# A change to a kernel

A Trainium2 kernel in raw Bass. Each change is traced through the code before it is run; then its result is given, and at the end why.

## The inputs

From the reference program:

~~~python
D_MODEL = 1024
BATCH = 1
SEQ = 512
DEPTH = 2
D_MIX = D_MODEL
LRU_WIDTH = D_MIX // 4
LRU_BLOCKS = 4
LRU_BLOCK_W = LRU_WIDTH // LRU_BLOCKS
CONV_WIDTH = 4
LRU_C = 8.0
MLA_HEADS = 6
MLA_NOPE = 64
MLA_ROPE = 32
MLA_V = 64
MLA_Q_RANK = 192
MLA_KV_RANK = 128
NSA_HEADS = 6
NSA_KV_HEADS = 2
NSA_GROUP = NSA_HEADS // NSA_KV_HEADS
NSA_HEAD_DIM = 64
NSA_KV = NSA_KV_HEADS * NSA_HEAD_DIM
CMP_LEN = 32
CMP_STRIDE = 16
CMP_HIDDEN = 128
SEL_LEN = 64
SEL_TOPK = 16
WINDOW = 512
FORCE_BONUS = 1.0e3
Q_BLOCK = 128
D_FF = 2816
N_EXPERTS = 8
TOP_K = 2
D_FF_EXPERT = 1408
N_DENSE = (DEPTH + 1) // 2
N_MOE = DEPTH // 2
ROPE_THETA = 10000.0
EPS = 1e-6
NEG_INF = -1.0e30
IN_SPLITS = (LRU_WIDTH, LRU_WIDTH,
             MLA_Q_RANK, MLA_KV_RANK, MLA_ROPE,
             NSA_HEADS * NSA_HEAD_DIM, NSA_KV, NSA_KV, NSA_KV, NSA_KV, NSA_KV, NSA_KV, 3 * NSA_HEADS)
IN_COLS = sum(IN_SPLITS)
kernel_name = 'hymba_style_lru_mla_nsa_moe_block'
~~~

The reference program's inputs, by name, type and shape:

~~~text
x: float32 [1, 512, 1024]
norm_mix: float32 [2, 1024]
w_in: float32 [2, 1024, 2034]
lru_conv_w: float32 [2, 4, 256]
lru_conv_b: float32 [2, 256]
lru_wa: float32 [2, 4, 64, 64]
lru_ba: float32 [2, 256]
lru_wx: float32 [2, 4, 64, 64]
lru_bx: float32 [2, 256]
lru_lambda: float32 [2, 256]
mla_q_norm: float32 [2, 192]
mla_w_uq: float32 [2, 192, 576]
mla_kv_norm: float32 [2, 128]
mla_w_ukv: float32 [2, 128, 768]
nsa_cmp_pos: float32 [2, 2, 32, 64]
nsa_cmp_w1: float32 [2, 2, 2048, 128]
nsa_cmp_w2: float32 [2, 2, 128, 64]
nsa_gate_b: float32 [2, 18]
w_out: float32 [2, 1024, 1024]
norm_ffn: float32 [2, 1024]
ffn_w_gate: float32 [1, 1024, 2816]
ffn_w_up: float32 [1, 1024, 2816]
ffn_w_down: float32 [1, 2816, 1024]
router_w: float32 [1, 1024, 8]
moe_w_gate: float32 [1, 8, 1024, 1408]
moe_w_up: float32 [1, 8, 1024, 1408]
moe_w_down: float32 [1, 8, 1408, 1024]
norm_final: float32 [1024]
~~~

## The kernel

This version passes the check below. Parts that the changes do not touch are left out, as marked.

~~~python
from contextlib import ExitStack
import concourse.bass as bass
from concourse import mybir
ALU = mybir.AluOpType
ACT = mybir.ActivationFunctionType
F32 = mybir.dt.float32
BF16 = mybir.dt.bfloat16
F16 = mybir.dt.float16
I32 = mybir.dt.int32
AX_X = mybir.AxisListType.X
P = 128
T = 512
TT = T // P
DM = 1024
KC = DM // P
DEPTH = 2
# ... lines 17 to 21 left out
NOPE, ROPE, HD = 64, 32, 64
# ... lines 23 to 30 left out
FE = 1408
# ... lines 32 to 48 left out
NF = len(FEAT)
# ... lines 50 to 69 left out
NW = NF + KC
GELU_ROOT = 0.7978845608028654
TANH_DUO, FINISH_DUO = 12, 14
WS, WR = 2, 3
# ... lines 74 to 80 left out
NPP = _at
# ... lines 82 to 87 left out
ITEMS = 2 * TT
# ... lines 89 to 95 left out
def trunk(nc, io, known):
    with ExitStack() as ctx:
# ... lines 98 to 106 left out
        def signal(family, *item, by=1):
            raised[family] = raised.get(family, 0) + by
            raised_to[(family,) + item] = raised[family]
            return sem_of(family), by
        def ready(family, *item):
            return sem_of(family), known[(family,) + item] if known else 1
# ... lines 113 to 119 left out
        ident = sb("ident", P)
        identb = sb("identb", P // 2)[:, :].bitcast(BF16)
        identh = sb("identh", P // 2)[:, :].bitcast(F16)
        lower = sb("lower", P)
        rot64 = sb("rot64", P)
        rot32 = sb("rot32", ROPE)
        ones = sb("ones", P)
        causal = sb("causal", T)
# ... lines 128 to 132 left out
        eps = sb("eps", 1)
        trig = sb("trig", 4 * T)
        cos64, sin64, cos32, sin32 = (trig[:, i * T:(i + 1) * T] for i in range(4))
        pp = sb("pp", DEPTH * NPP)
# ... lines 137 to 148 left out
        wring_hi, wring_lo = (v[:, :].bitcast(F16).rearrange("p (s k m) -> p s k m", s=WR, k=KC)
# ... lines 150 to 211 left out
        sq = room(2 * T).rearrange("p (s t) -> p s t", s=2)
        rms, rstd = room(T), room(T)
        early, early_sq = tmp[:, 2, :], tmp[:, 3, :]
# ... lines 215 to 271 left out
        bank = [ctx.enter_context(nc.psum_tensor(f"bank{i}", [P, T], F32)) for i in range(8)]
        RING = 8
# ... lines 274 to 276 left out
        ring_of = {}
        last_reader = {}
        dense_sems = ("gate_mm", "up_mm", "silu", "product", "act_ready", "down_mm", "y_added", "hi_ready", "lo_ready",
# ... lines 280 to 283 left out
        moe_sems = ("hi_ready", "lo_ready", "up_mm", "down_mm", "silu", "product", "act_ready", "y_out", "turned_mm",
# ... lines 285 to 293 left out
        def par(l, name, i=0, n=1):
            a = l * NPP + PC[name] + i
            return pp[:, a:a + n]
        def roped_tensor(name, c):
            return {"q": qn[:, c, :], "kc": kcT, "ks": ksT, "kw": kwT, "kpe": kpe[NOPE:DQK, :]}[name]
        def feat_index(name, c):
            return [(f[0], f[1]) for f in FEAT].index((name, c))
        still = identb.unsqueeze(1).broadcast_to([P, TT, P])
        def spare(pe, n, b, w, x):
# ... lines 303 to 311 stand in the diff
                for f in range(FC):
                    slot = f % GS
                    pe.wait_ge(D["lo_ready"], e * FC + f + 1)
                    pe.wait_ge(D["product"], e * FC + FC + last_in(2, f) + 1)
                    def gate_or_up(g, k):
                        return product(bank[2 * (f % 2) + g][:, :], gu_hi[:, slot, g, k, :], gu_lo[:, slot, g, k, :],
                                       hh[:, k, :], hl[:, k, :], k == 0, k == KC - 1)
                    if f == 0:
                        for k in range(KC):
                            pe.wait_ge(*ready("hl", 0, "ffn", k))
                            gate_mm = gate_or_up(0, k)
                            if k == KC - 1:
                                gate_mm.then_inc(D["gate_mm"], 1)
                            up_mm = gate_or_up(1, k)
                        up_mm.then_inc(D["up_mm"], 1)
                    else:
                        for k in range(KC):
                            gate_mm = gate_or_up(0, k)
                        gate_mm.then_inc(D["gate_mm"], 1)
                        for k in range(KC):
                            up_mm = gate_or_up(1, k)
                        up_mm.then_inc(D["up_mm"], 1)
                pe.wait_ge(D["wd_lo_ready"], e * FC + 2 * FC)
                pe.wait_ge(D["y_added"], e * KC + KC - 4 + 1)
                spare(pe, 8, bank[4], wd_hi[:, 0, 0:P], wd_hi[:, 0, 0:T])
                pe.wait_ge(D["act_ready"], e * FC + FC)
                for m in range(KC):
                    pe.wait_ge(D["y_added"], e * KC + KC + m - 4 + 1)
                    for f in range(FC):
                        mm = product(bank[4 + m % 4][:, :], wd_hi[:, f, m * P:(m + 1) * P],
                                     wd_lo[:, f, m * P:(m + 1) * P], act_hi[:, f, :], act_lo[:, f, :],
# ... lines 343 to 352 stand in the diff
                for i in range(TT):
                    t = slice(i * P, (i + 1) * P)
                    out = b[:, i * NE:(i + 1) * NE]
                    pe.matmul(out, hh[:, k, t], wrt_hi[:, k, :], start=(k == 0 and i == 0), stop=False,
                              skip_group_check=True)
                    pe.matmul(out, hh[:, k, t], wrt_lo[:, k, :], start=False, stop=False, skip_group_check=True)
                    mm = pe.matmul(out, hl[:, k, t], wrt_hi[:, k, :], start=False, stop=(k == KC - 1),
                                   skip_group_check=True)
                if k == KC - 1:
                    mm.then_inc(*signal("router_mm"))
                for i in range(TT):
                    ring_of[("tok_h", i)] = 4 + i
                    mm = pe.transpose(bank[4 + i][:, :].bitcast(BF16)[:, k * P:(k + 1) * P],
                                      hh[:, k, i * P:(i + 1) * P], identb)
                    if k == KC - 1:
                        mm.then_inc(*signal("tok_h_mm", i))
                if k < KC - 1:
                    spare(pe, 3, beside, identb, still)
            def turn_half(src, family, unit, dtype):
                for i in range(TT):
                    b = take((family, i), (family, i), 4)[:, :].bitcast(dtype)
                    for k in range(KC):
                        mm = pe.transpose(b[:, k * P:(k + 1) * P], src[:, k, i * P:(i + 1) * P], unit)
                    mm.then_inc(*signal(family + "_mm", i))
            b = take(("count",), ("places",), 4)
            spare(pe, 9, b, identb, still)
            pe.wait_ge(*ready("sel"))
            pe.wait_ge(*ready("counters"))
            for j in range(TT):
                mm = pe.matmul(b[:, TT * NE:(TT + 1) * NE], onesb, selb[:, j, :], start=(j == 0), stop=(j == TT - 1))
            for i in range(TT):
                for j in range(i + 1):
                    mm = pe.matmul(b[:, i * NE:(i + 1) * NE], lowerb if j == i else onesb, selb[:, j, :],
                                   start=(j == 0), stop=(j == i))
            mm.then_inc(*signal("count_mm"))
            turn_half(hl, "tok_l", identh, F16)
# ... lines 389 to 422 left out
        def experts_pe(pe, product):
# ... lines 424 to 476 left out
            def up_stream(G):
# ... lines 478 to 481 left out
                pe.wait_ge(M["product"], FC + G - 1)
# ... lines 483 to 531 left out
            with pe.If(over > 0):
                pe.wait_ge(M["gathered"], NE * KC)
                pe.wait_ge(M["product"], FC + NG)
                pe.wait_ge(M["turned"], TURNED[NE])
                pe.wait_ge(M["turned_last"], 1)
                with pe.Fori(1, ROUNDS) as r:
                    with pe.Fori(0, NE) as e:
# ... lines 539 to 549 left out
                        for f in range(FC):
                            pe.wait_ge(M["lo_ready"], n * FC + FC + f + 1)
                            pe.wait_ge(M["product"], n * FC + FC + last_in(2, f) + 1)
# ... lines 553 to 557 left out
                        pe.wait_ge(M["product"], n * FC + 2 * FC)
# ... lines 559 to 570 left out
        def experts_act(act):
# ... lines 572 to 579 left out
            def result(j, cap):
                out, src = results_part(j, cap)
                act.activation(out, src, ACT.Copy, scale=1.0 / (SW * SX)).then_inc(M["y_out"], 1)
            def turned(j, b, cap, by):
                out, src = turned_part(j, b, cap)
                act.copy(out, src).then_inc(M["turned"], by)
# ... lines 586 to 602 left out
            for G in range(NG):
                n, f = divmod(G, FC)
                act.wait_ge(M["up_mm"], G + 1)
                if G >= 2:
                    act.wait_ge(M["product"], FC + G - 1)
# ... lines 608 to 646 left out
            with act.If(over > 0):
                act.wait_ge(M["down_mm"], FC + NG)
                act.wait_ge(M["stored_last"], STORED[NE] - STORED[NE - 1])
                with act.Fori(1, ROUNDS) as r:
                    with act.Fori(0, NE) as e:
# ... lines 652 to 661 left out
                        for f in range(FC):
                            act.wait_ge(M["up_mm"], n * FC + f + 1)
                            act.wait_ge(M["product"], n * FC + FC + last_in(2, f) + 1)
# ... lines 665 to 679 left out
        def experts_dve(dve, places):
# ... lines 681 to 697 left out
            def split_product(b, two, three, cap, n_product, n_split):
                dve.scalar_tensor_tensor(out=eaf[:, two, 0:cap], in0=b[:, cap:2 * cap], scalar=1.0 / SW,
                                         in1=esg[:, two, 0:cap], op0=ALU.mult, op1=ALU.mult).then_inc(M["product"], 1)
                dve.wait_ge(M["product"], n_product)
# ... lines 702 to 794 left out
        def _(pe):
            place = [0]
            def take(job, reader, banks=RING):
                at = place[0] % banks
                place[0] = at + 1
                if at in last_reader:
                    pe.wait_ge(*ready(*last_reader[at]))
                last_reader[at] = reader
                ring_of[job] = at
                return bank[at]
            def emptied(*banks):
                for at in banks:
                    pe.wait_ge(*ready(*last_reader[at]))
            def norm_sum(tag, chunks, rows):
                b = take(("ssq",) + tag, ("rms",) + tag)
                for k in range(chunks):
                    pe.wait_ge(*ready("sq", *tag, k))
# ... lines 812 to 823 stand in the diff
                return pe.matmul(out, w_lo, x_hi, start=False, stop=last)
            pe.sem_inc(D["up_mm"], FC)
            pe.sem_inc(D["down_mm"], KC)
            pe.sem_inc(M["down_mm"], FC)
            pe.wait_ge(*ready("first_consts"))
            for l in range(DEPTH):
                place[0] = 1
# ... lines 831 to 847 stand in the diff
                            name, c, rows, p0 = FEAT[j]
                            J = NW * l + j
                            mm = product(pair[j][p0:p0 + rows, :], wring_hi[:, J % WR, k, 0:rows],
                                         wring_lo[:, J % WR, k, 0:rows], hh[:, k, :], hl[:, k, :], k == 0, k == KC - 1)
                            if k == KC - 1:
                                mm.then_inc(*signal("w_used", J))
                def hidden_beside(step, which):
# ... lines 855 to 857 left out
                    b = take(("hid", l, s), ("hid", l, s))
# ... lines 859 to 866 left out
                def feat(j):
# ... lines 868 to 872 left out
                    b = take(("feat", l, j), ("feat", l, j))
                    J = NW * l + j
                    pe.wait_ge(*ready("w_lo", J))
                    hidden = hidden_beside("feat", j)
                    for k in range(KC):
                        for _ in zip(range(LP // KC), hidden):
                            pass
                        mm = product(b[p0:p0 + rows, :], wring_hi[:, J % WR, k, 0:rows],
                                     wring_lo[:, J % WR, k, 0:rows], hh[:, k, :], hl[:, k, :], k == 0, k == KC - 1)
                    mm.then_inc(*signal("w_used", J))
                def tok(i):
                    if i == 0:
                        pe.wait_ge(*ready("wtok_lo", l))
                    b = take(("tok", l, i), ("tok", l, i))
                    t = slice(i * P, (i + 1) * P)
                    hidden = hidden_beside("tok", i)
                    for k in range(KC):
                        for _ in zip(range(LP // KC), hidden):
                            pass
                        mm = product(b[:, 0:TOKW], hh[:, k, t], hl[:, k, t], wtok_hi[:, k, :], wtok_lo[:, k, :],
                                     k == 0, k == KC - 1)
                    mm.then_inc(*signal("tok_mm", l, i))
                def rope_turn(which):
                    name, c = which
                    src = roped_tensor(name, c)
# ... lines 898 to 900 left out
                    b = take(("rot", l, name, c), ("roped", l, name, c))
                    pe.wait_ge(*(ready("kpe_up", l) if name == "kpe" else ready("feat", l, feat_index(name, c))))
                    if name == "kpe":
                        mm = pe.matmul(b[NOPE:DQK, :], rot32[NOPE:DQK, :], src, start=True, stop=True)
                    else:
                        mm = pe.matmul(b[:, :], rot64[:, :], src, start=True, stop=True)
# ... lines 907 to 909 left out
                def uq(h):
# ... lines 911 to 913 left out
                    b = take(("uq", l, h), ("qrope", l, h))
# ... lines 915 to 999 left out
                def turn(g):
                    u, i = divmod(g, TT)
                    if 0 < g < TT:
                        spare(pe, 2, out_bank[0], identb, still)
                    for ab in range(2):
# ... lines 1005 to 1010 left out
                        for kb in range(i + 1):
                            at = kb if ab == 0 else i - kb
                            mm = pe.transpose(turn_bank[n % 2][:, at * P:(at + 1) * P],
                                              Pt[u % 2][:, ab, OFF[i] + kb * P:OFF[i] + (kb + 1) * P],
                                              ident[:, :])
                        mm.then_inc(*signal("pt_mm", l, n))
                def values(u, kb):
# ... lines 1018 to 1020 left out
                    if opens and kb == 0:
# ... lines 1022 to 1024 left out
                        if before is not None:
                            pe.wait_ge(*ready("mix", l, before))
# ... lines 1027 to 1055 left out
                for m in range(KC):
                    J = NW * l + NF + m
                    b = take(("out", l, m), ("x_mixed", l, m))
                    pe.wait_ge(*ready("w_lo", J))
                    if m == 0:
                        spare(pe, 7, b, wring_hi[:, J % WR, 0, :], wring_hi[:, J % WR, 0:4, :])
                        pe.wait_ge(*ready("mix", l, 4))
                        pe.wait_ge(*ready("lru_out", l, LC - 1))
                    for k in range(KC):
                        mm = product(b[:, :], wring_hi[:, J % WR, k, :], wring_lo[:, J % WR, k, :], mixh[:, k, :],
                                     mixl[:, k, :], k == 0, k == KC - 1)
# ... lines 1067 to 1075 stand in the diff
        def _(act):
            norms = []
            def squares(tag, parts):
                for k, (src, r, wait) in enumerate(parts):
                    if wait is not None:
                        act.wait_ge(*wait)
                    if k >= 2:
                        act.wait_ge(*ready("ssq", *tag, k - 2))
                    act.activation(sq[0:r, k % 2, :], src, ACT.Square).then_inc(*signal("sq", *tag, k))
            def root(tag, parts, width):
                act.wait_ge(*ready("ssq", *tag, parts - 1))
# ... lines 1087 to 1093 stand in the diff
                root(tag, len(parts), width)
            def halves(tag):
                for k in range(KC):
                    act.wait_ge(*ready("hf", *tag, k))
                    act.activation(hh[:, k, :], hf[:, k % 2, :], ACT.Copy,
                                   scale=SX).then_inc(*signal("hh", *tag, k))
            def w_hi(J):
                act.wait_ge(*ready(f"wstage{J % WS}", J))
                if J >= WR:
                    act.wait_ge(*ready("w_used", J - WR))
                act.activation(wring_hi[:, J % WR, :, :], wstage[:, J % WS, :, :], ACT.Copy,
# ... lines 1105 to 1113 left out
            def dense_half(e, ahead):
                for f in range(FC):
                    act.wait_ge(D["gate_mm"], e * FC + f + 1)
                    act.wait_ge(D["product"], e * FC + FC + last_in(2, f) + 1)
                    act.activation(sg[:, f % 2, :], bank[2 * (f % 2)][:, :], ACT.Silu,
                                   scale=1.0 / (SW * SX)).then_inc(D["silu"], 1)
                    if f + LEAD < FC:
                        gu_hi_part(e, f + LEAD)
# ... lines 1122 to 1128 stand in the diff
                if l > 0:
                    for J in range(NW * l, NW * l + WS):
                        w_hi(J)
                act.activation(rms[:, 0:1], eps[:, 0:1], ACT.Sqrt)
                if l == 0:
                    for k in range(KC):
# ... lines 1135 to 1138 left out
                        act.activation(first_sq(k), xT[:, k, :], ACT.Square).then_inc(*signal("sq", l, "mix", k))
                    for J in range(WS):
                        w_hi(J)
                else:
                    squares((l, "mix"), [(xT[:, KC - 1, :], P, x_ready(l, 0))])
                root((l, "mix"), 1, DM)
                halves((l, "mix"))
                for J in range(NW * l + WS, NW * l + WR):
# ... lines 1147 to 1150 left out
                def feat(j):
                    name, c, rows, p0 = FEAT[j]
                    act.wait_ge(*ready("w_used", NW * l + j))
                    b = bank[ring_of[("feat", l, j)]]
# ... lines 1155 to 1161 left out
                    if j < NF - 1:
                        w_hi(NW * l + j + WR)
# ... lines 1164 to 1169 left out
                def tok(i):
                    act.wait_ge(*ready("tok_mm", l, i))
                    act.activation(vtok[:, i, :], bank[ring_of[("tok", l, i)]][:, 0:TOKW], ACT.Copy,
                                   scale=1.0 / (SW * SX)).then_inc(*signal("tok", l, i))
                def latent_squares(which):
# ... lines 1175 to 1177 left out
                    else:
                        act.wait_ge(*ready("feat", l, feat_index("kvdn", 0)))
                        act.wait_ge(*ready("ssq", l, "q", 0))
# ... lines 1181 to 1183 left out
                def uq(h):
                    act.wait_ge(*ready("uq_mm", l, h))
                    act.activation(qh[0:DQK, h, :], bank[ring_of[("uq", l, h)]][0:DQK, :], ACT.Copy,
                                   scale=SCALE_MLA).then_inc(*signal("uq", l, h))
                def uk(j):
                    act.wait_ge(*ready("uk_mm", l, j))
                    b = bank[ring_of[("uk", l, j)]]
# ... lines 1191 to 1193 left out
                def uv(i):
# ... lines 1195 to 1197 left out
                    act.copy(vm[:, i, :], bank[ring_of[("uv", l, i)]][:, 0:HEADS * HD]).then_inc(*signal("uv", l, i))
# ... lines 1199 to 1218 left out
                def lru_gates(c):
# ... lines 1220 to 1222 left out
                    act.activation(sq[:, c, :], bank[ring_of[("lru", l, c, 0)]][:, :], ACT.Sigmoid,
                                   bias=par(l, "ba", c)).then_inc(*signal("lru", l, c, 0))
                    act.wait_ge(*ready("lru_mm", l, c, 1))
                    act.activation([rms, rstd][c], bank[ring_of[("lru", l, c, 1)]][:, :], ACT.Sigmoid,
                                   bias=par(l, "bx", c)).then_inc(*signal("lru", l, c, 1))
# ... lines 1228 to 1238 left out
                def lru_root(_):
                    for c in range(LC):
                        act.wait_ge(*ready("lru_step", "square", l, c))
                        act.activation(tmp[:, 2 + c, :], tmp[:, 2 + c, :],
                                       ACT.Sqrt).then_inc(*signal("lru_root", l, c))
                def turn_cmp(_):
                    for h in range(HEADS):
                        act.wait_ge(*ready("pct_mm", l, h))
                        act.copy(PTc[0:NCMP, h, :],
                                 bank[ring_of[("pct", l, h)]][0:NCMP, :]).then_inc(*signal("pct", l, h))
# ... lines 1249 to 1256 left out
                def exps(g):
# ... lines 1258 to 1261 left out
                    for ab in range(2):
                        n, N, at = 2 * g + ab, (i + 1) * P, 2 * i + ab
                        act.wait_ge(*ready("nmx", l, n))
                        act.activation(Pt[u % 2][:, ab, OFF[i]:OFF[i] + N], score_bank[n % 4][:, 0:N], ACT.Exp,
                                       bias=nmx[:, n % 8:n % 8 + 1], scale=-1.0,
                                       accum_out=ssum[:, u % 2, at:at + 1]).then_inc(*signal("p", l, n))
# ... lines 1268 to 1277 left out
                for g in range(ND + 3):
                    if g < ND:
                        exps(g)
                    if g == 2:
                        w_hi(NW * l + NF - 1 + WR)
# ... lines 1283 to 1286 left out
                for m in range(WR, KC):
                    w_hi(NW * l + NF + m)
# ... lines 1289 to 1295 left out
                act.activation(rms[:, 0:1], eps[:, 0:1], ACT.Sqrt)
                norm_rms((l, "ffn"), [(xT[:, KC - 1, :], P, ready("x_mixed", l, KC - 1))], DM)
                halves((l, "ffn"))
# ... lines 1299 to 1308 left out
                else:
                    for family, tok_, dtype in (("tok_h", tok_h, BF16), ("tok_l", tok_l, F16)):
                        for i in range(TT):
                            act.wait_ge(*ready(family + "_mm", i))
                            act.copy(tok_[:, i, :], bank[ring_of[(family, i)]][:, :].bitcast(dtype)
                                     ).then_inc(*signal(family, i))
                    experts_act(act)
            act.activation(rms_row[:, 0:1], eps[:, 0:1], ACT.Sqrt)
            for i in range(TT):
# ... lines 1318 to 1321 left out
                act.activation(rms_row[:, i:i + 1], total[:, i:i + 1], ACT.Sqrt, bias=eps[:, 0:1],
# ... lines 1323 to 1328 left out
        def _(dve):
            chained = sem("dve_chained")
            chain = [0]
            def link(ins):
                chain[0] += 1
                ins.then_inc(chained, 1)
# ... lines 1335 to 1346 stand in the diff
                if name == "hf":
                    lower_half(tag, KC - 1)
            def lower_half(tag, k):
                dve.wait_ge(*ready("hh", *tag, k))
                dve.scalar_tensor_tensor(out=hl[:, k, :], in0=hf[:, k % 2, :], scalar=SX, in1=hh[:, k, :],
                                         op0=ALU.mult, op1=ALU.subtract).then_inc(*signal("hl", *tag, k))
            def w_remainder(J):
                dve.wait_ge(*ready("w_hi", J))
                dve.scalar_tensor_tensor(out=wring_lo[:, J % WR, :, :], in0=wstage[:, J % WS, :, :], scalar=SW,
                                         in1=wring_hi[:, J % WR, :, :], op0=ALU.mult,
                                         op1=ALU.subtract).then_inc(*signal("w_lo", J))
            def keep(chunk, src, label):
                link(dve.tensor_scalar(mixh[:, chunk, :], src, SX, None, ALU.mult))
                dve.scalar_tensor_tensor(out=mixl[:, chunk, :], in0=src, scalar=SX, in1=mixh[:, chunk, :],
                                         op0=ALU.mult, op1=ALU.subtract).then_inc(*signal(*label))
            def rope(dst, src, rotated, cos, sin, a, b, label):
                link(dve.tensor_tensor(a, src, cos, ALU.mult))
                link(dve.tensor_tensor(b, rotated, sin, ALU.mult))
                if dst.shape != a.shape:
                    a, b = (v.unsqueeze(1).broadcast_to(list(dst.shape)) for v in (a, b))
                dve.tensor_tensor(dst, a, b, ALU.add).then_inc(*signal(*label))
# ... lines 1368 to 1378 left out
            def dense_half(e, ahead):
                for f in range(FC):
# ... lines 1381 to 1384 left out
                    dve.scalar_tensor_tensor(out=af[:, f % 2, :], in0=bank[2 * (f % 2) + 1][:, :],
                                             scalar=1.0 / SW, in1=sg[:, f % 2, :], op0=ALU.mult,
                                             op1=ALU.mult).then_inc(D["product"], 1)
                    dve.wait_ge(D["product"], e * FC + FC + f + 1)
# ... lines 1389 to 1398 left out
                for m in range(KC):
                    if not ahead and m >= KC - WS:
                        w_remainder(NW + m - (KC - WS))
# ... lines 1402 to 1405 left out
            dve.sem_inc(D["product"], FC)
            dve.sem_inc(D["y_added"], KC)
            dve.sem_inc(D["wd_lo_ready"], FC)
            dve.sem_inc(M["product"], FC)
            dve.sem_inc(M["lo_ready"], FC)
            dve.wait_ge(*ready("first_consts"))
            for l in range(DEPTH):
                if l == 0:
                    for k in range(1, KC):
                        dve.wait_ge(*ready("sq", l, "mix", k))
                        if k >= 2:
                            dve.wait_ge(*ready("summed", k - 1))
                        dve.tensor_tensor(early, first_sq(0) if k == 1 else early, first_sq(k),
# ... lines 1419 to 1470 left out
                def rope_step(which):
                    name, c = which
                    src = roped_tensor(name, c)
# ... lines 1474 to 1538 left out
                def cmp_probs(_):
# ... lines 1540 to 1549 left out
                    dve.reciprocal(ginv, gates).then_inc(*signal("ginv", l))
# ... lines 1551 to 1588 left out
                def scale(g):
# ... lines 1590 to 1600 left out
                    dve.reciprocal(r, r).then_inc(*signal("scale", l, g))
                    dve.wait_ge(*ready("scale", l, g))
                def scaled(n):
                    u, at = divmod(n, ITEMS)
# ... lines 1605 to 1629 left out
                for m in range(KC):
                    dve.wait_ge(*ready("w_used", NW * l + NF + m))
# ... lines 1632 to 1655 left out
                else:
# ... lines 1657 to 1675 left out
                    b = bank[ring_of[("count",)]]
# ... lines 1677 to 1680 left out
                    link(dve.tensor_tensor(cmp3, rank.unsqueeze(1).broadcast_to(square),
                                           rank.unsqueeze(2).broadcast_to(square), ALU.is_gt))
                    link(dve.tensor_reduce(rank, cmp3, AX_X, ALU.add))
                    link(dve.tensor_tensor(perm, rank.unsqueeze(1).broadcast_to(square),
                                           index.unsqueeze(2).broadcast_to(square), ALU.is_equal))
                    link(dve.tensor_tensor(cmp3, perm, index.unsqueeze(1).broadcast_to(square), ALU.mult))
                    link(dve.tensor_reduce(load, cmp3, AX_X, ALU.add))
                    dve.tensor_copy(order[:, :], load).then_inc(*signal("order"))
                    def by_rank(out, of_expert):
                        link(dve.tensor_tensor(cmp1, of_expert.unsqueeze(2).broadcast_to(full),
                                               perm.unsqueeze(1).broadcast_to(full), ALU.mult))
# ... lines 1692 to 1697 left out
                    def places():
# ... lines 1699 to 1701 left out
                        link(dve.reciprocal(rsm, rsm))
                        link(dve.tensor_tensor(lg, gate, rsm.unsqueeze(2).broadcast_to([P, TT, NE]), ALU.mult))
# ... lines 1704 to 1712 left out
                        for which, at, out in ((key_first, 0, gate_first), (key_second, TT, gate_second)):
                            link(dve.tensor_tensor(pick, key, which.unsqueeze(2).broadcast_to([P, TT, NE]), ALU.is_equal))
                            link(dve.tensor_tensor(pick, pick, gate, ALU.mult))
                            link(dve.tensor_reduce(out, pick, AX_X, ALU.add))
                            dve.tensor_scalar(row_index[:, at:at + TT], which, -1.0, None,
                                              ALU.add).then_inc(*signal("rows"))
                        link(dve.tensor_tensor(cmp3, count.unsqueeze(1).broadcast_to(square), perm, ALU.mult))
# ... lines 1720 to 1730 left out
            for i in range(TT + 1):
# ... lines 1732 to 1736 left out
                if i >= 1:
# ... lines 1738 to 1740 left out
                    if i == 1:
                        dve.reciprocal(rstd_row[:, 0:1], rms_row[:, 0:1]).then_inc(*signal("row_rstd"))
                        continue
                    link(dve.reciprocal(rstd_row[:, i - 1:i], rms_row[:, i - 1:i]))
                    dve.wait_ge(*ready("second_added", i - 1))
                    dve.scalar_tensor_tensor(out=first_row[i - 1], in0=second_row[i - 1], scalar=rstd_row[:, i - 1:i],
# ... lines 1747 to 1752 stand in the diff
            pool.memset(iota[:, :], 0.0).then_inc(*signal("by_pool", "zeros"))
            pool.wait_ge(*ready("by_pool", "zeros"))
            def early_squares(tag, wait):
                for k in range(KC - 1):
                    pool.wait_ge(*wait(k))
                    if k == 0:
                        pool.tensor_tensor(early, xT[:, k, :], xT[:, k, :], ALU.mult).then_inc(*signal("early", *tag, k))
                        continue
                    if k >= 2:
                        pool.wait_ge(*ready("early", *tag, k - 1))
                    pool.tensor_tensor(early_sq, xT[:, k, :], xT[:, k, :], ALU.mult).then_inc(*signal("early_sq", *tag, k))
                    pool.wait_ge(*ready("early_sq", *tag, k))
                    pool.wait_ge(*ready("early", *tag, k - 1))
                    pool.tensor_tensor(early, early, early_sq, ALU.add).then_inc(*signal("early", *tag, k))
            for l in range(DEPTH):
                if l > 0:
                    early_squares((l, "mix"), lambda k: (D["y_added"], KC * HALVES + k + 1))
                for s, src in enumerate((kcT, vcT)):
# ... lines 1771 to 1775 left out
                    for g in range(2):
                        rows = src[g * HD:(g + 1) * HD, :]
# ... lines 1778 to 1788 left out
                if l == 0:
                    pool.wait_ge(*ready("nmx", l, 0))
                    blank = results_dram.rearrange("(p a) d -> p (a d)", p=P).rearrange("p (a n) -> p a n", n=256)
                    for a in range(0, blank.shape[1], 16):
                        n = min(16, blank.shape[1] - a)
                        pool.dma_start(blank[:, a:a + n, :], iota[:, 0:256].unsqueeze(1).broadcast_to([P, n, 256])
                                       ).then_inc(*signal("blank", by=16))
                pool.wait_ge(*ready("lru_out", l, LC - 1))
                early_squares((l, "ffn"), lambda k: ready("x_mixed", l, k))
                if l == 1:
                    pool.wait_ge(*ready("late_consts"))
                    pool.tensor_copy(lowerb, lower[:, :]).then_inc(*signal("counters"))
                    pool.tensor_copy(onesb, ones[:, :]).then_inc(*signal("counters"))
# ... lines 1802 to 1816 left out
        def _(sp):
            for k in range(0, KC, 2):
                sp.dma_start(xT[:, k:k + 2, :], io["x"][:, k * T:(k + 2) * T].rearrange("p (k t) -> p k t", k=2)
                             ).then_inc(*signal(f"x_loaded{k // 2}", by=16))
            def chunk(J):
                if J >= WS:
                    sp.wait_ge(*ready("w_lo", J - WS))
# ... lines 1824 to 1830 stand in the diff
            for l in range(DEPTH):
                if l > 0:
                    sp.wait_ge(*x_ready(l, 0))
                for J in range(NW * l + WS, NW * (l + 1)):
                    chunk(J)
                    j = J - NW * l
# ... lines 1837 to 1847 left out
                    if j == 8 and l == 1:
                        sp.wait_ge(*ready("blank"))
                        sp.dma_start(iota[:, :], io["iota"]).then_inc(*signal("late_consts", by=16))
                        for name, dst in (("lower", lower), ("tri", tri), ("byrank", byrank)):
                            sp.dma_start(dst[:, :], io[name]).then_inc(*signal("late_consts", by=16))
# ... lines 1853 to 1864 left out
                for J in range(NW * (l + 1), NW * (l + 1) + WS):
# ... lines 1866 to 1871 left out
def tables(np):
    t = {}
    pos = np.arange(T, dtype=np.float32)
    def rope(d, rows, at):
# ... lines 1876 to 1880 left out
        for a in range(at, at + rows, d):
# ... lines 1882 to 1884 left out
    t["cos64"], t["sin64"] = rope(HD, P, 0)
    t["cos32"], t["sin32"] = rope(ROPE, ROPE, NOPE)
    t["sin32"][DQK:UQ] = t["sin32"][NOPE:DQK]
    t["ident"] = np.eye(P, dtype=np.float32)
    r = np.arange(P)
    t["rot64"] = (r[:, None] == (r ^ 32)[None, :]).astype(np.float32)
    t["rot32"] = ((r[:, None] % ROPE) == (np.arange(ROPE) ^ 16)[None, :]).astype(np.float32)
    t["ones"] = np.ones((P, P), np.float32)
# ... lines 1893 to 1896 left out
    t["causal"] = np.zeros((P, T), np.float32)
    t["causal"][:, T - P:] = np.where(r[None, :] <= r[:, None], 0.0, NEG)
# ... lines 1899 to 1906 left out
def kernel(x, norm_mix, w_in, lru_conv_w, lru_conv_b, lru_wa, lru_ba, lru_wx, lru_bx, lru_lambda,
# ... lines 1908 to 1913 left out
    A = np.asarray
# ... lines 1915 to 1919 left out
    pp = np.zeros((P, DEPTH, NPP), np.float32)
# ... lines 1921 to 1940 left out
    for l in range(DEPTH):
        w = w_in[l].reshape(KC, P, -1).transpose(1, 0, 2)
        for j, (name, c, rows, p0) in enumerate(FEAT):
            at = where[name][0] + c * P
# ... lines 1945 to 1975 left out
    dense = [A(v)[0].reshape(DM, 2, FE).transpose(1, 0, 2) for v in (ffn_w_gate, ffn_w_up)]
# ... lines 1977 to 1995 left out
~~~

## The check

Each version is built for the chip and then run in the instruction-level simulator with its race detector on. The run must end, and the outputs must be finite and agree with the reference within bounds. A version can fail by a data race, a semaphore race, a deadlock, NaN or inf, wrong values, a read of memory that it has not written, or a refusal by the build. The simulator fills memory that was never written with NaN and refuses most reads of bytes that still belong to an earlier tile.

## Change 1, to the kernel above

~~~diff
--- before.py
+++ after.py
@@ -303,9 +303,12 @@
             for _ in range(n):
                 pe.matmul(b[:, :].rearrange("p (k n) -> p k n", k=TT) if len(x.shape) == 3 else b[:, :], w, x,
                           start=True, stop=True)
-        def dense(pe, product):
+        rows_bank = {(0, "mix"): 0, (1, "mix"): 0, (0, "ffn"): 6, (1, "ffn"): 3}
+        def dense(pe, product, spread):
             pe.wait_ge(*ready(*last_reader[RING - 1]))
-            spare(pe, 26, bank[RING - 1], identb, still)
+            spare(pe, 4, bank[RING - 1], identb, still)
+            spread((0, "ffn"))
+            spare(pe, 7, bank[RING - 1], identb, still)
             for reader in last_reader.values():
                 pe.wait_ge(*ready(*reader))
             with pe.Fori(0, HALVES) as e:
@@ -343,10 +346,12 @@
                                      f == 0, f == FC - 1)
                     mm.then_inc(D["down_mm"], 1)
             pe.wait_ge(D["y_added"], KC * (HALVES + 1))
-        def route(pe, take, product):
+        def route(pe, take, product, spread):
             b = take(("router",), ("lg",), 4)
             pe.wait_ge(*ready("router_lo"))
-            spare(pe, 26, b, identb, still)
+            spare(pe, 4, b, identb, still)
+            spread((1, "ffn"))
+            spare(pe, 7, b, identb, still)
             beside = bank[(ring_of[("router",)] + 1) % 4]
             for k in range(KC):
                 pe.wait_ge(*ready("hl", 1, "ffn", k))
@@ -812,12 +817,24 @@
                     r = rows[k]
                     pe.matmul(b[:, :], ones[0:r, :], sq[0:r, k % 2, :], start=(k == 0),
                               stop=(k == chunks - 1)).then_inc(*signal("ssq", *tag, k))
+            def token_sums(b, squares_, first):
+                for i in range(TT):
+                    mm = pe.matmul(b[:, i:i + 1], squares_[:, i * P:(i + 1) * P], ones[:, 0:1], start=first and i == 0,
+                                   stop=True, skip_group_check=True)
+                return mm
+            def spread(tag):
+                at = rows_bank[tag]
+                if at in last_reader:
+                    pe.wait_ge(*ready(*last_reader[at]))
+                pe.wait_ge(*ready("rstd", "diagonal", *tag))
+                pe.matmul(bank[at][:, :], ones[:, :], sq[:, 1, :], start=True,
+                          stop=True).then_inc(*signal("ssq", "spread", *tag))
             def norm_sum_late(tag):
                 b = take(("ssq",) + tag, ("rms",) + tag)
                 pe.wait_ge(*ready("early", *tag, KC - 2))
-                pe.matmul(b[:, :], ones[:, :], early, start=True, stop=False)
+                token_sums(b, early, True)
                 pe.wait_ge(*ready("sq", *tag, 0))
-                pe.matmul(b[:, :], ones[:, :], sq[:, 0, :], start=False, stop=True).then_inc(*signal("ssq", *tag, 0))
+                token_sums(b, sq[:, 0, :], False).then_inc(*signal("ssq", *tag, 0))
             def product(out, w_hi, w_lo, x_hi, x_lo, first, last):
                 pe.matmul(out, w_hi, x_hi, start=first, stop=False)
                 pe.matmul(out, w_hi, x_lo, start=False, stop=False)
@@ -831,17 +848,20 @@
                 if l == 0:
                     b = take(("ssq", l, "mix"), ("rms", l, "mix"))
                     pe.wait_ge(*ready("summed", KC - 1))
-                    pe.matmul(b[:, :], ones[:, :], early, start=True, stop=True).then_inc(*signal("ssq", l, "mix", 0))
+                    token_sums(b, early, True).then_inc(*signal("ssq", l, "mix", 0))
                 else:
                     norm_sum_late((l, "mix"))
                 def first_feats():
                     pair = [take(("feat", l, j), ("feat", l, j)) for j in range(2)]
                     if l == 0:
-                        spare(pe, 6, pair[0], ones[:, :], early)
+                        spare(pe, 1, pair[0], ones[:, :], early)
+                    else:
+                        spare(pe, 4, pair[0], wring_hi[:, NW * l % WR, 0, :], wring_hi[:, NW * l % WR, 0:4, :])
+                    spread((l, "mix"))
                     for j in range(2):
                         pe.wait_ge(*ready("w_lo", NW * l + j))
                     if l > 0:
-                        spare(pe, 26, pair[0], wring_hi[:, NW * l % WR, 0, :], wring_hi[:, NW * l % WR, 0:4, :])
+                        spare(pe, 7, pair[0], wring_hi[:, NW * l % WR, 0, :], wring_hi[:, NW * l % WR, 0:4, :])
                     for k in range(KC):
                         pe.wait_ge(*ready("hl", l, "mix", k))
                         for j in range(2):
@@ -1067,9 +1087,9 @@
                     mm.then_inc(*signal("w_used", J))
                 norm_sum_late((l, "ffn"))
                 if l == 0:
-                    dense(pe, product)
+                    dense(pe, product, spread)
                 else:
-                    route(pe, take, product)
+                    route(pe, take, product, spread)
                     pe.wait_ge(*ready("places"))
                     experts_pe(pe, product)
         @block.scalar
@@ -1087,7 +1107,8 @@
                 if norms:
                     act.wait_ge(*ready("rstd", *norms[-1]))
                 norms.append(tag)
-                act.activation(rms[:, :], bank[ring_of[("ssq",) + tag]][:, :], ACT.Sqrt, bias=eps[:, 0:1],
+                n = TT if tag in rows_bank else T
+                act.activation(rms[:, 0:n], bank[ring_of[("ssq",) + tag]][:, 0:n], ACT.Sqrt, bias=eps[:, 0:1],
                                scale=1.0 / width).then_inc(*signal("rms", *tag))
             def norm_rms(tag, parts, width):
                 squares(tag, parts)
@@ -1122,7 +1143,7 @@
                         wd_hi_part(e, f + LEAD)
                     elif ahead:
                         gu_hi_part(e + 1, f + LEAD - FC)
-            for name, dst in (("eps", eps), ("ones", ones), ("pp", pp)):
+            for name, dst in (("eps", eps), ("ones", ones), ("pp", pp), ("ident", ident)):
                 act.dma_start(dst[:, :], io[name]).then_inc(*signal("first_consts", by=16))
             act.wait_ge(*ready("first_consts"))
             for l in range(DEPTH):
@@ -1335,12 +1356,24 @@
                 dve.wait_ge(chained, chain[0])
             def normed(tag, parts, name):
                 dve.wait_ge(*ready("rms", *tag))
-                dve.reciprocal(rstd, rms).then_inc(*signal("rstd", *tag))
-                dve.wait_ge(*ready("rstd", *tag))
+                inverse = rstd
+                if tag in rows_bank:
+                    dve.reciprocal(rstd[:, 0:TT], rms[:, 0:TT]).then_inc(*signal("rstd", *tag))
+                    dve.wait_ge(*ready("rstd", *tag))
+                    blocks = [P, TT, P]
+                    dve.tensor_tensor(sq[:, 1, :].rearrange("p (i t) -> p i t", i=TT),
+                                      ident[:, :].unsqueeze(1).broadcast_to(blocks),
+                                      rstd[:, 0:TT].unsqueeze(2).broadcast_to(blocks),
+                                      ALU.mult).then_inc(*signal("rstd", "diagonal", *tag))
+                    dve.wait_ge(*ready("ssq", "spread", *tag))
+                    inverse = bank[rows_bank[tag]]
+                else:
+                    dve.reciprocal(rstd, rms).then_inc(*signal("rstd", *tag))
+                    dve.wait_ge(*ready("rstd", *tag))
                 for k, (dst, src, gain, r) in enumerate(parts):
                     if name == "hf" and k >= 2:
                         dve.wait_ge(*ready("hl", *tag, k - 2))
-                    dve.scalar_tensor_tensor(out=dst, in0=src, scalar=gain, in1=rstd[0:r, :], op0=ALU.mult,
+                    dve.scalar_tensor_tensor(out=dst, in0=src, scalar=gain, in1=inverse[0:r, :], op0=ALU.mult,
                                              op1=ALU.mult).then_inc(*signal(name, *tag, k))
                     if name == "hf" and k >= 1:
                         lower_half(tag, k - 1)
@@ -1747,6 +1780,7 @@
                                              in1=gfin, op0=ALU.mult, op1=ALU.mult).then_inc(*signal("out", i - 1))
         @block.gpsimd
         def _(pool):
+            pool.wait_ge(*ready("first_consts"))
             pool.wait_ge(*ready("consts"))
             pool.tensor_copy(identb, ident[:, :]).then_inc(*signal("by_pool", "unit"))
             pool.tensor_copy(identh, ident[:, :]).then_inc(*signal("by_pool", "unit"))
@@ -1824,7 +1858,7 @@
                 sp.dma_start(wstage[:, J % WS, :, :], io["w_chunk"][J]).then_inc(*signal(f"wstage{J % WS}", J, by=16))
             for J in range(WS):
                 chunk(J)
-            for name, dst in (("ident", ident), ("causal", causal), ("rot64", rot64), ("rot32", rot32), ("cos64", cos64),
+            for name, dst in (("causal", causal), ("rot64", rot64), ("rot32", rot32), ("cos64", cos64),
                               ("sin64", sin64), ("cos32", cos32), ("sin32", sin32), ("crow", crow)):
                 sp.dma_start(dst[:, :], io[name]).then_inc(*signal("consts", by=16))
             sp.dma_start(cmask, io["cmask"]).then_inc(*signal("consts", by=16))
~~~

### Trace

1. Hunks in order.
- `rows_bank` added; `dense` gains `spread`, and 26 spares on bank 7 become 4, spread, 7.
- `route`: the same split, with spread on bank 3.
- `token_sums`, `spread` added; `norm_sum_late` fills PSUM columns 0..3 instead of 512 columns.
- Layer starts: token sums, spread into bank 0, some spares moved ahead of the `w_lo` wait.
- Callers pass `spread`.
- ACT `root`: reads and writes 4 columns for the four tags.
- `ident` moves from `consts` on sp to `first_consts` on act.
- DVE `normed`: 4-column reciprocal, diagonal into `sq[:, 1, :]`, PSUM bank as `in1`.
- Pool: extra wait on `first_consts`.

2. Arithmetic of the sums. For i=0..3, `pe.matmul(b[:, i:i + 1], squares_[:, i * P:(i + 1) * P], ones[:, 0:1], ...)` puts on partition p the sum over features of token 128i+p. `early` and `sq[:, 0, :]` are [128, 512], so each stationary is 128x128 and the output is [128, 1]. This sums the same chunks as before.

3. Do the written-bits give the right accumulation? The first call at i=0 has start=True, which clears the bits of the whole bank in all four quadrants and sets column 0. i=1,2,3 use start=False on clear bits, so they overwrite. The second call (`first=False`) finds all four columns set and adds. The Trainium skill's PSUM page states this rule, including that groups open at once in the same bank × quadrant cannot each clear. ACT reads `[:, 0:n]` with n=4, exactly the written columns. No stale column enters.

4. Arithmetic of the spread. The diagonal is `ident[p,t] * rstd[p,i]` at column 128i+t. `ones.T @` it gives on every partition rstd[t,i] at column 128i+t, the value formerly in `rstd[m, 128i+t]`. One nonzero term per column, so no cancellation. Shapes [P,4,128] agree on all three operands; both inputs lie in SBUF from partition 0. In hf, `in0=src` is SBUF and `in1=inverse[0:r, :]` PSUM, so only one tensor input comes from PSUM, as the skill's PSUM page requires. Output 512 fp32 fills one bank.

5. `rstd` read after write on DVE: the reciprocal increments `rstd`, followed by `dve.wait_ge(*ready("rstd", *tag))`. The diagonal increments `("rstd", "diagonal", *tag)`, a later value of the same family, raised only by DVE in program order; PE waits for it. `ssq` is raised only by PE. Each of the two families is raised by one engine alone, so neither wait can be met by another engine's increment.

6. Who else touches `sq[:, 1, :]`? Layer 0 mix: `first_sq` is left out; but DVE consumes those squares before `summed`, then PE, ACT and the `rms` wait precede the diagonal. The next ACT writes (latent squares) wait for features, which need PE's `w_used`, issued after the spread. At ffn the last writer is DVE's `lru_decay` c=1, whose consumers precede `lru_out`, `mix` and `x_mixed`. At layer 1, DVE itself waited for the previous `("ssq","spread")`. The reuse is ordered.

7. Bank 0 for mix. `place[0] = 1`, so ssq takes bank 1 and the pair banks 2 and 3. DVE reads bank 0 for k=0..7 without being registered in `last_reader`. Can a later take overwrite it early? `first_feats` waits `ready("hl", l, "mix", k)` for k=0..7, and `lower_half(tag, k)` follows hf k on DVE; hl 7 comes after the last hf. Any later PE write of bank 0 follows that. At layer 1 bank 0 was used by the dense loop: its ACT reader feeds `silu`, product, down and `y_added`, and PE ended on `pe.wait_ge(D["y_added"], KC * (HALVES + 1))`. Closed there.

8. Bank 6 at layer 0 ffn. `spread` waits on `last_reader[6]`, an x_mixed or the rms reader, either of which finishes before the diagonal. Spares write bank 7 only. In the loop f=0 writes banks 0 and 1 and waits hl k up to 7; bank 4 is spared later, and bank 6 is written at m=2, after `act_ready`. No write of bank 6 while DVE reads it.

9. Bank 3 at layer 1 ffn. With ssq at s, router takes (s+1)%4 and `beside` is (s+2)%4. `spare(pe, 3, beside, identb, still)` runs between chunks while DVE reads bank 3. Does either equal 3? That would need s%4 equal to 2 or 1. The takes that fix s stand partly in left-out lines, so this cannot be settled; s%4 of 0 or 3 is safe. The `tok_h` transposes write banks 4 to 7, never 3. `count` comes after all hl waits.

10. Moved read: at layer 1 `spare(pe, 4, pair[0], wring_hi[:, NW * l % WR, 0, :], ...)` now stands before the `w_lo` wait. Who orders the writes? ACT runs `for J in range(NW * l, NW * l + WS): w_hi(J)` before `squares((l, "mix"), ...)`, and PE already waited `ready("sq", *tag, 0)` in `norm_sum_late`. ScalarE's queue is strict FIFO by the skill's PSUM page, and that increment fires when the later activation completes. The next `w_hi(NW*l+2)` writes another slot of three. Layer 0's one spare reads `ones` and `early`, both complete. The spares' output in pair[0] is overwritten by a start at k=0.

11. Could the new PE-to-DVE edge close a cycle? Mix: before spread PE has waited only for old readers and the sums; `w_lo` waits come after it. Dense: `last_reader[7]` and the sums. Route: spread stands behind `pe.wait_ge(*ready("router_lo"))`. If DVE made router_lo after hf of ffn, this would deadlock; its producer is left out. The old code placed 26 spares after that wait to fill the norm's latency, which only makes sense with router_lo early, but that is no proof.

12. `ident`: four DMAs raise `first_consts` to 64, and the known table records the last value. PE and DVE wait for it at their start; Pool's new wait precedes `tensor_copy(identb, ident[:, :])`. The `consts` total falls by 16 with its waits computed. All printed readers are covered.

13. `rms` and `rstd` columns 4..511 are now unwritten by these four norms. DVE reads only 0:4 for those tags; the q and kv tags still write all 512 first. `if norms: act.wait_ge(*ready("rstd", *norms[-1]))` still guards `rms`.

14. Weighing: nothing printed fails. The riskiest new access is DVE's read of the spread banks outside `last_reader`, closed by the hl waits for mix and ffn; remaining doubt lies in `beside` against bank 3 and the producer of `router_lo`. The forecast is a pass.

Verdict before the run: it passes the check (chance of passing: 82 in 100).

### Result

The version passed the check. It also gave the right result on a Trainium2 chip.

## Why change 1 passed

A near version failed with a data race:

~~~text
RaceCondition: Single-core race (core 0)
READ(ident) without proper synchronization with prior op WRITE(ident) that updates consts to 16, but this READ only waited on consts >= 0. The prior op is SDMA packets on HWDGE queue of SP (qSPDynamicHW) engines 0,1,2,3,4,5,6,7,8,9,10,11,12,13,14,15 (#6 on engine 0).
Prior Instruction I-17662 :  SP DMACopy out=[dt.float32@ident_set:[[128, 128], [1, 128]]] in=[dt.float32@in_ident_set:[[128, 128], [1, 128]]] queue=qSPDynamicHW mode=Copy oob_is_err=True cce_op=AluOpType.bypass single_packet=False ant_dge_precooked=True  update:S[consts]+=16
[cut]
~~~

From that version to this one:

~~~diff
--- before.py
+++ after.py
@@ -1144,5 +1144,5 @@
                     elif ahead:
                         gu_hi_part(e + 1, f + LEAD - FC)
-            for name, dst in (("eps", eps), ("ones", ones), ("pp", pp)):
+            for name, dst in (("eps", eps), ("ones", ones), ("pp", pp), ("ident", ident)):
                 act.dma_start(dst[:, :], io[name]).then_inc(*signal("first_consts", by=16))
             act.wait_ge(*ready("first_consts"))
@@ -1781,4 +1781,5 @@
         @block.gpsimd
         def _(pool):
+            pool.wait_ge(*ready("first_consts"))
             pool.wait_ge(*ready("consts"))
             pool.tensor_copy(identb, ident[:, :]).then_inc(*signal("by_pool", "unit"))
@@ -1858,5 +1859,5 @@
             for J in range(WS):
                 chunk(J)
-            for name, dst in (("ident", ident), ("causal", causal), ("rot64", rot64), ("rot32", rot32), ("cos64", cos64),
+            for name, dst in (("causal", causal), ("rot64", rot64), ("rot32", rot32), ("cos64", cos64),
                               ("sin64", sin64), ("cos32", cos32), ("sin32", sin32), ("crow", crow)):
                 sp.dma_start(dst[:, :], io[name]).then_inc(*signal("consts", by=16))
~~~

The easiest break is the new early read of `ident`. DVE now builds the diagonal from `ident[:, :].unsqueeze(1)`, and its printed prologue waits only for `first_consts`.

In the near version `ident` was loaded by SP under `consts`. The message names that SP DMACopy raising `consts` by 16 and a read of `ident` that "only waited on consts >= 0". The cut message does not name the reader. It is likely the DVE diagonal, first at layer 0 "mix".

Here ACT loads `ident` under `first_consts`. Four DMAs of 16 bring the semaphore to 64. The code's `signal` overwrites `raised_to` at each one, so `ready` looks up the last value, 64, and DVE and PE wait for all four. The rule comes from the message and the DMA skill page: only the DMA's full completion count shows that its data has landed. Pool copies `ident` to `identb` and `identh`, so it needs the added `first_consts` wait, since `consts` no longer covers that load.

In the kernel before the change Pool's copies were covered by `pool.wait_ge(*ready("consts"))`, and DVE had no diagonal read. The PSUM operand is also held: bank 0 is read by all eight hf products, and `first_feats` waits for every hl before later work.

The trace in hindsight. Step 12 decided it: `ident` moved to `first_consts`, 4 x 16 = 64, with waits on PE, DVE and Pool. 

Step 14 ranked the spread banks above `ident`, though the near version broke on `ident`. Step 9 (bank 3 against `beside`) and step 11 (the producer of `router_lo`) rested on left-out lines; the pass settles both for the simulator, and the chip run gave the right result. Step 6 also leaned on left-out LRU consumers and `first_sq`.

To carry over. When a change makes an engine read a constant earlier, check that this engine waits for the semaphore of that constant's DMA, itself or through a signal of an engine that has waited for it; when the load moves to another semaphore, check every old reader's wait as well.
